# A change to a kernel

A Trainium2 kernel in Tile. Each change is traced through the code before it is run; then its result is given, and at the end why.

## The inputs

From the reference program:

~~~python
D_MODEL = 1024
BATCH = 1
SEQ = 256
DEPTH = 2
GRID_W = 64
CTX_LEN = 256
A_WIDTH = 512
A_GROUPS = 4
CHUNK = 128
MLA_HEADS = 8
QK_NOPE = 64
QK_ROPE = 32
V_DIM = 64
Q_RANK = 256
KV_RANK = 128
ROPE_BASE = 10000.0
Q_BLOCK = 128
C_WIDTH = 512
C_BLOCKS = 8
C_BLOCK_W = C_WIDTH // C_BLOCKS
CONV_W = 4
CONV_LEFT = 2
LRU_C = 8.0
N_BRANCH = 3
BRANCH_W = 512
OFF_AU = 0
OFF_AV = OFF_AU + A_WIDTH
OFF_CQ = OFF_AV + A_WIDTH
OFF_CKV = OFF_CQ + Q_RANK
OFF_KR = OFF_CKV + KV_RANK
OFF_CX = OFF_KR + QK_ROPE
OFF_CG = OFF_CX + C_WIDTH
OFF_GATE = OFF_CG + C_WIDTH
N_IN = OFF_GATE + N_BRANCH * D_MODEL
N_EXPERTS = 16
N_GROUPS = 4
EXPERTS_PER_GROUP = N_EXPERTS // N_GROUPS
TOP_K = 2
D_EXPERT = 512
ROUTED_SCALE = 2.5
EPS = 1e-6
kernel_name = 'hybrid_gated_mixer_moe_trunk'
~~~

The reference program's inputs, by name, type and shape:

~~~text
x: float32 [1, 256, 1024]
c: float32 [1, 1024]
ctx: float32 [1, 256, 1024]
c_ctx: float32 [1024]
w_ada: float32 [2, 1024, 6144]
b_ada: float32 [2, 6144]
w_in: float32 [2, 1024, 5536]
a_ln_g: float32 [2, 512]
a_ln_b: float32 [2, 512]
w_s: float32 [2, 4, 128, 128]
b_s: float32 [2, 4, 128]
q_norm_g: float32 [2, 256]
w_uq: float32 [2, 256, 768]
kv_norm_g: float32 [2, 128]
w_ukv: float32 [2, 128, 1024]
conv_w: float32 [2, 4, 512]
conv_b: float32 [2, 512]
w_r: float32 [2, 2, 8, 64, 64]
b_r: float32 [2, 2, 512]
w_i: float32 [2, 2, 8, 64, 64]
b_i: float32 [2, 2, 512]
lru_lambda: float32 [2, 2, 512]
w_br: float32 [2, 3, 512, 1024]
w_o: float32 [2, 1024, 1024]
ln1_g: float32 [2, 1024]
ln1_b: float32 [2, 1024]
w_router: float32 [1024, 16]
router_bias: float32 [16]
w_gate: float32 [2, 16, 1024, 512]
w_up: float32 [2, 16, 1024, 512]
w_down: float32 [2, 16, 512, 1024]
ln2_g: float32 [2, 1024]
ln2_b: float32 [2, 1024]
~~~

## The kernel

This version passes the check below. Parts that the changes do not touch are left out, as marked.

~~~python
import math
from contextlib import ExitStack
import numpy as np
import concourse.bass as bass
import concourse.tile as tile
from concourse import mybir
from concourse.bass import ds
import concourse._compat as _compat
def _quiet(msg, *args, **kwargs):
    pass
_compat.warn_once_per_call_stack = _quiet
_compat.log.warn_once_per_call_stack = _quiet
# ... lines 13 to 16 left out
F = mybir.dt.float32
FR = mybir.dt.float32r
# ... lines 19 to 24 left out
ET = mybir.EngineType
# ... lines 26 to 28 left out
NL = 2
EPS = 1e-6
ALPHA = (2.0 * NL) ** 0.25
# ... lines 32 to 53 left out
def build(tc, I, out, dbg=None):
    nc = tc.nc
    with ExitStack() as ctx:
        _body(ctx, tc, nc, I, out, dbg or {})
def _body(ctx, tc, nc, I, out, dbg):
    P = ctx.enter_context(tc.tile_pool(name="P", bufs=1))
    PG = ctx.enter_context(tc.tile_pool(name="PG", bufs=NPG))
    XP = ctx.enter_context(tc.tile_pool(name="XP", bufs=8))
    PS = ctx.enter_context(tc.tile_pool(name="PS", bufs=4, space=PSUM))
    DR = ctx.enter_context(tc.tile_pool(name="DR", bufs=1, space=DRAM))
    ctx.enter_context(tc.manual_schedule())
    pe, act, dve, pool, sp = nc.tensor, nc.scalar, nc.vector, nc.gpsimd, nc.sync
    def dump(name, src):
        if name in dbg:
            pool.dma_start(dbg[name], src)
    def acc():
        return PS.tile([128, 512], F, tag="acc", name="acc", bufs=4)
    def sd():
        return PS.tile([128, 512], F, tag="sd", name="sd", bufs=4)
    def page(dt=F):
        return PG.tile([128, 2048], dt, tag="pg", name="pg")
    def xtile():
        return XP.tile([128, 512], F, tag="x", name="x")
# ... lines 77 to 84 stand in the diff
    dve.memset(ones, 1.0)
    mhalf = P.tile([128, 8], F, name="mhalf")
    dve.memset(mhalf, -0.5)
    cond = P.tile([128, 8, 32], F, name="cond")
    dve.memset(cond, 0.0)
    craw = P.tile([128, 8, 2], F, name="craw")
    act.dma_start(craw, I["cond"])
    act.activation(cond[:, :, 0:2], craw, AF.Silu)
    wrt = P.tile([128, 8, 16], F, name="wrt")
    rbias = P.tile([128, 16], F, name="rbias")
    rope = P.tile([128, 256], F, name="rope")
    ramp = P.tile([128, 2, 16], F, name="ramp")
    pool.iota(ramp[:, 0], pattern=[[-1, 16]], base=16, channel_multiplier=0,
              allow_small_or_imprecise_dtypes=True)
    pool.iota(ramp[:, 1], pattern=[[32, 16]], base=0, channel_multiplier=0,
              allow_small_or_imprecise_dtypes=True)
    low = P.tile([128, 4, 4], F, name="low")
    pool.memset(low, 0.0)
# ... lines 103 to 148 stand in the diff
        for a, s in enumerate(srcs):
            dve.bn_stats(st[:, a, :], s)
        mv = P.tile([128, 4], F, tag="mv", name="mv", bufs=4)
        dve.bn_aggr(mv[:, 0:2], st)
        pool.tensor_scalar(mv[:, 2:3], mv[:, 1:2], EPS, None, op0=ALU.add)
        pool.tensor_tensor(mv[:, 2:3], mv[:, 2:3], mhalf[:, 0:1], op=ALU.pow)
# ... lines 155 to 172 stand in the diff
        return raw[:, 2 * (p % 2):2 * (p % 2) + 2, :]
    def load_page(key, src):
        streams[key] = []
        for a in range(src.shape[-1] // 2048):
            t = page()
            sp.dma_start(t, src[:, 2048 * a:2048 * a + 2048])
            streams[key].append(t)
    orders, lates, loaded = [], [], [0] * NL
    for l in range(NL):
        ada = [("ada", l, i, h) for i in range(2, 5) for h in range(2)]
        late = [("ada", l, 5, h) for h in range(2)]
        if l + 1 < NL:
            ada += late
            ada += [("ada", l + 1, 1, h) for h in range(2)]
            late = [("ada", l + 1, 0, h) for h in range(2)]
        else:
            ada, late = ada + late, []
        o = []
        for ch, n in zip(HEADS[l], ADAS[l]):
            o += [("in", ch)] + [ada.pop(0) for _ in range(n)]
        for kb in range(3):
            o += [("in", CH_G + 2 * kb)]
            if ada:
                o += [ada.pop(0)]
            o += [("br", kb, 0)]
            if ada:
                o += [ada.pop(0)]
            o += [("in", CH_G + 2 * kb + 1), ("br", kb, 1)]
            if kb < 2 and ada:
                o += [ada.pop(0)]
        assert not ada
        o += [("wo", 0), ("wo", 1)]
        orders.append(o)
        lates.append(late)
    def load_next(l):
# ... lines 208 to 211 left out
        if o[0] == "ada":
            load_page(o, I["wada"][o[1], 2 * o[2] + o[3]])
        else:
            src = I[{"in": "win", "br": "wbr", "wo": "wo"}[o[0]]][l, o[1]]
            load_page((l,) + o, src if o[0] != "br" else src[:, 2048 * o[2]:2048 * o[2] + 2048])
        return True
    def load_cols(l):
        cols = P.tile([128, NCOL], F, tag="cols", name="cols")
        pool.dma_start(cols, I["cols"][l])
        lc = P.tile([128, 6, 8], F, tag="lc", name="lc")
# ... lines 222 to 243 left out
    def h_pages():
        for n in ("hi", "lo"):
            H[n] = [page(FR).rearrange("p (k t) -> p k t", k=4) for _ in range(2)]
    for l in range(NL):
        first = l == 0
        tiles = (0, 1, 2, 3) if first else (2, 3)
        T = len(tiles)
        CAP = 512 if first else 256
# ... lines 252 to 258 stand in the diff
        if first:
            h_pages()
        hhi, hlo = H["hi"], H["lo"]
        aux = {}
        def fetch(nm):
            for n in (range(6) if nm == "b" else (6,)):
                aux[n] = k2("aux")
                pool.dma_start(aux[n], I["aux"][l, :, n * 512:(n + 1) * 512])
        def k2(name="k2", dt=F):
            return K2.tile([128, 512], dt, tag="k2", name=name)
        def w_uq(k, h):
            return aux[2 * k + h // 4][:, (h % 4) * 128:(h % 4) * 128 + 128]
        def split(raw, tiles=None):
            hi, lo = tiles or [WP.tile([128, 2, 512], FR, tag="w" + nm, name="w" + nm) for nm in ("hi", "lo")]
            act.activation(hi, raw, AF.Copy)
            dve.tensor_tensor(lo, raw, hi.bitcast(F), op=ALU.subtract)
# ... lines 275 to 283 left out
        def h_tok(k, i, s=None):
            s = s or slice(128 * i, 128 * i + 128)
            return hhi[k // 4][:, k % 4, s], hlo[k // 4][:, k % 4, s]
        def in_units(ch, idx, evac, channel_major=False, width=lambda i: slice(0, 512)):
            us = []
            state = {}
            for p in range(4):
                def prep(p=p):
                    state[p] = presplit.pop((l, ch, p), None) or split(in_raw(l, ch, p))
                def mm(p=p):
                    hi, lo = state.pop(p)
                    if p == 0:
                        state["ps"] = [acc() for _ in idx]
                    for n, i in enumerate(idx):
                        ps = state["ps"][n]
                        for kk in range(2):
                            k = 2 * p + kk
                            if channel_major:
                                s = slice(128 * i, 128 * i + 128)
# ... lines 303 to 308 left out
                us.append(Unit(prep, mm))
            return us
        ysplit = {}
        def br_units(kb, n, evac):
            us = []
            state = {}
            for p in range(2):
                def prep(p=p):
                    raw = streams[l, "br", kb, n][0].rearrange("p (k c) -> p k c", k=4)
                    state[p] = split(raw[:, 2 * p:2 * p + 2, :])
                def mm(p=p):
                    need(ORDERS[l][kb])
                    hi, lo = state.pop(p)
                    if p == 0:
                        state["ps"] = [acc() for _ in tiles]
                    for a, i in enumerate(tiles):
                        ps = state["ps"][a]
                        s = slice(128 * a, 128 * a + 128)
                        for kk in range(2):
                            k = 2 * p + kk
                            yh, yl = ysplit[ORDERS[l][kb]][k]
                            mm3(ps, (yh[:, s], yl[:, s]), (hi[:, kk, :], lo[:, kk, :]), k == 0, k == 3)
                        if p == 1:
                            evac(a, i, ps)
# ... lines 333 to 345 stand in the diff
        credit = {}
        def step(g):
            try:
                next(g[1])
# ... lines 350 to 365 left out
        qs = slice(0, 512) if first else slice(256, 512)
        cx, cg = {}, {}
        def ev_cx(n, i, ps):
            cx[i] = k2("cx")
            act.activation(cx[i], ps, AF.Copy)
# ... lines 371 to 373 left out
        def gen_c():
            xc = {}
            for c in range(4):
# ... lines 377 to 381 left out
                for k, o, i in ((0, slice(2, 256), slice(0, 254)), (1, slice(1, 256), slice(0, 255)),
                                (3, slice(0, 255), slice(1, 256))):
# ... lines 384 to 387 left out
            for d in range(2):
                for cc in ((0, 1, 2, 3),):
                    A, G, S = {}, {}, {}
                    for c in cc:
                        q = 4 * d + c
                        pr, pi = sd(), sd()
                        pe.matmul(pr, wbd[2 * d][:, 128 * c:128 * c + 128], xc[c], start=True, stop=True)
                        pe.matmul(pi, wbd[2 * d + 1][:, 128 * c:128 * c + 128], xc[c], start=True, stop=True)
                        S[c], G[c], A[c] = k2("S"), k2("G"), k2("A")
                        act.activation(S[c], pr, AF.Tanh, scale=0.5, bias=lc[:, 4, q:q + 1])
                        act.activation(G[c], pi, AF.Tanh, scale=0.5, bias=lc[:, 5, q:q + 1])
                        act.activation(A[c], S[c], AF.Exp, scale=lc[:, 3, q:q + 1], bias=lc[:, 3, q:q + 1])
# ... lines 400 to 402 left out
                        dve.tensor_tensor(a2, A[c], A[c], op=ALU.mult)
# ... lines 404 to 407 left out
                    for c in cc:
                        dve.tensor_tensor(G[c], G[c], S[c], op=ALU.mult)
                        if d == 0:
                            dve.tensor_tensor_scan(S[c], A[c], G[c], 0.0, op0=ALU.mult, op1=ALU.add)
                            rec[c] = S[c]
                        else:
                            dve.tensor_tensor_scan(S[c][:, 255::-1], A[c][:, 255::-1], G[c][:, 255::-1], 0.0,
# ... lines 415 to 437 left out
        def gen_a():
            gb, bb = k2("lnb"), k2("lnb")
# ... lines 440 to 457 left out
            for g in range(4):
                pt = sd()
# ... lines 460 to 471 left out
        ms = P.tile([128, 4, 2], F, tag="ms", name="ms")
# ... lines 473 to 477 left out
        def gen_b():
# ... lines 479 to 503 left out
            for b in range(2):
                pt = sd()
# ... lines 506 to 510 left out
            pt = sd()
# ... lines 512 to 516 left out
            pt = sd()
# ... lines 518 to 550 left out
            def scores(h):
                sm = P.tile([128, 2, 4], F, tag="sm", name="sm", bufs=2)
                bank = {}
# ... lines 554 to 562 left out
                mt = slice(0, 4) if first else slice(2, 4)
# ... lines 564 to 578 left out
            def ptrans(h):
                for n, g in enumerate(groups):
                    pt = sd()
                    for b in range(4):
                        s = slice(128 * b, 128 * b + 128)
                        pe.transpose(pt[:, s], Pr[h, g][:, s], ident)
                    PT[h, g] = k2("PT")
                    if n == 2:
                        act.activation(PT[h, g], pt, AF.Copy)
                    else:
                        dve.tensor_copy(PT[h, g], pt)
            ysplit[YB] = []
            def pv(hp):
                po = sd()
                for g in groups:
                    for a, i in enumerate(g):
                        nk = 4 if i >= 2 else 2
                        oc = 128 * (i if first else i - 2)
                        for b in range(nk):
                            for hh in range(2):
                                h = 2 * hp + hh
                                pb = 2 * a + b
                                pe.matmul(po[64 * hh:64 * hh + 64, oc:oc + 128], V[b][:, 64 * h:64 * h + 64],
                                          PT[h, g][:, 128 * pb:128 * pb + 128], start=b == 0, stop=b == nk - 1,
                                          skip_group_check=True)
                hi, lo = k2("yhi", FR), k2("ylo", FR)
                act.activation(hi[:, :NT], po[:, :NT], AF.Copy)
                dve.tensor_tensor(lo[:, :NT], po[:, :NT], hi[:, :NT].bitcast(F), op=ALU.subtract)
                ysplit[YB].append((hi, lo))
# ... lines 608 to 641 left out
        def gen_wo():
            for n in range(2):
                for k in range(8):
                    raw = streams[l, "wo", n][k // 4].rearrange("p (k c) -> p k c", k=4)[:, k % 4]
                    hi, lo = k2("wohi", FR), k2("wolo", FR)
                    act.activation(hi, raw, AF.Copy)
                    dve.tensor_tensor(lo, raw, hi.bitcast(F), op=ALU.subtract)
                    wosp[n, k] = (hi, lo)
# ... lines 650 to 660 stand in the diff
               CH_C0: (ev_c0, False, range(4), c0w),
               CH_AU: (ev_au, False, tiles), CH_AV: (ev_av, False, tiles)}
        units = []
        starts, fetches, ends = {}, {}, {}
        for o in orders[l]:
# ... lines 666 to 669 left out
            elif o[0] == "in":
                kb, n = divmod(o[1] - CH_G, 2)
                units += in_units(o[1], list(tiles), ev_gate)
                if (kb, n) == (2, 1):
                    starts[len(units)] = [("wo", gen_wo(), (("wo", 0), ("wo", 1)), 4)]
            elif o[0] == "br":
                units += br_units(o[1], o[2], ev_br(o[1], o[2]))
            elif o[0] == "ada":
                units.append(ada_unit(o[1:]))
        for n, (nm, g, y, chs) in enumerate((("c", gen_c, YC, (CH_CX, CH_CG)), ("b", gen_b, YB, (CH_C0,)),
                                             ("a", gen_a, YA, (CH_AU, CH_AV)))):
            at = max(ends[ch] for ch in chs) + STARTS[l][n]
            starts.setdefault(at, []).append((nm, g(), (y,), RATE[l][n]))
            if n:
                fetches.setdefault(max(at - FETCH[l][n - 1], 1 if not first else 3), []).append(nm)
        n0, ahead = 0, 0
        if first:
            stctx = ExitStack()
# ... lines 688 to 698 stand in the diff
                cxp.append(page())
                sp.dma_start(cxp[h], I["win"][0, CH_CX, :, 2048 * h:2048 * h + 2048])
# ... lines 701 to 708 stand in the diff
                    k = 4 * h + kk
                    hf[kk] = ST.tile([128, 512], F, tag="hf", name="hf", bufs=4)
                    dve.tensor_scalar(hf[kk][:, 0:256], xT[h][:, kk, 0:256], modc[:, 1, 1, k:k + 1],
                                      modc[:, 0, 1, k:k + 1], op0=ALU.mult, op1=ALU.add)
                    act.activation(hf[kk][:, 256:512], xT[h][:, kk, 256:512], AF.Identity,
                                   scale=modc[:, 1, 0, k:k + 1], bias=modc[:, 0, 0, k:k + 1])
                for kk in q:
                    act.activation(hhi[h][:, kk, :], hf[kk], AF.Copy)
                    dve.tensor_tensor(hlo[h][:, kk, :], hf[kk], hhi[h][:, kk, :].bitcast(F), op=ALU.subtract)
# ... lines 718 to 730 left out
            pool.dma_start(rope, I["rope"])
            pool.dma_start(wrt, I["wrt"])
            pool.dma_start(rbias, row_bc(I["rbias"], 0, 16))
# ... lines 734 to 736 left out
        K2 = mixctx.enter_context(tc.tile_pool(name=f"K2_{l}", bufs=K2N[l], reuse_waits="tile"))
        wbd = []
        for n in range(4):
            t = k2("wbd")
            pool.dma_start(t, I["wbd"][l, :, n * 512:(n + 1) * 512])
            wbd.append(t)
# ... lines 743 to 747 left out
        for n, un in enumerate(units):
            if n < n0:
                continue
            for nm in fetches.get(n, ()):
                fetch(nm)
            gens.extend(starts.get(n, ()))
            while ahead < min(n + 3, len(units)) and (ahead <= n + 1 or units[n + 1].free):
# ... lines 755 to 761 stand in the diff
        flo = [page(FR).rearrange("p (i c) -> p i c", i=2) for _ in range(T // 2)]
        lg = PS.tile([128, 512], F, tag="sd", name="lg", bufs=4)
        mT = {}
        def m_trans(i):
            mT[i] = []
            for h in range(2):
                pt = sd()
                for c in range(4):
                    pe.transpose(pt[:, 128 * c:128 * c + 128], M[i, h][:, 128 * c:128 * c + 128], ident)
                hi, lo = k2("mhi", FR), k2("mlo", FR)
                act.activation(hi, pt, AF.Copy, scale=0.5)
                dve.scalar_tensor_tensor(lo, pt, 0.5, hi.bitcast(F), op0=ALU.mult, op1=ALU.subtract)
                mT[i].append((hi, lo))
            if first:
# ... lines 776 to 782 stand in the diff
        ytile = {}
        def o_mm(i):
            ytile[i] = []
            for n in range(2):
                need(("wo", n))
                ps = acc()
                for k in range(8):
                    s = slice(128 * (k % 4), 128 * (k % 4) + 128)
                    hi, lo = mT[i][k // 4]
                    mm3(ps, (hi[:, s], lo[:, s]), wosp[n, k], k == 0, k == 7)
                ytile[i].append(ps)
        def ln1(a, i):
            m = 1 if i < 2 else 0
            for n in range(2):
                t = k2("t")
                dve.tensor_tensor(t, ytile[i][n], bc[m, "g1", n], op=ALU.mult)
                dve.scalar_tensor_tensor(X[i][n], X[i][n], ALPHA, t, op0=ALU.mult, op1=ALU.add)
            mv = norm_stats(X[i], None, K2)
            neg_mu_rstd(mv)
            for n in range(2):
                act.activation(X[i][n], X[i][n], AF.Identity, scale=mv[:, 2:3], bias=mv[:, 3:4])
# ... lines 804 to 810 stand in the diff
                dve.tensor_tensor(fr[:, n], fr[:, n], bc[m, "B", n], op=ALU.add)
                act.activation(fhi[a // 2][:, a % 2, 512 * n:512 * n + 512], fr[:, n], AF.Copy)
        def fsplit(a, i):
            for n in range(2):
                s = slice(512 * n, 512 * n + 512)
                dve.tensor_tensor(flo[a // 2][:, a % 2, s], fraw[i][:, n], fhi[a // 2][:, a % 2, s].bitcast(F),
                                  op=ALU.subtract)
        late = []
        def route(a, i):
            m = 1 if i < 2 else 0
            fT = []
            for n in range(2):
                pt = sd()
                for c in range(4):
                    pe.transpose(pt[:, 128 * c:128 * c + 128], X[i][n][:, 128 * c:128 * c + 128], ident)
                t = k2("fT")
                for c in range(4):
                    k, cs = 4 * n + c, slice(128 * c, 128 * c + 128)
                    if n == 0 or a < T - 1:
                        act.activation(t[:, cs], pt[:, cs], AF.Identity, scale=modc[:, 1, m, k:k + 1],
                                       bias=modc[:, 0, m, k:k + 1])
                    else:
                        dve.tensor_scalar(t[:, cs], pt[:, cs], modc[:, 1, m, k:k + 1], modc[:, 0, m, k:k + 1],
                                          op0=ALU.mult, op1=ALU.add)
                fT.append(t)
            for k in range(8):
                pe.matmul(lg[:, 16 * a:16 * a + 16], fT[k // 4][:, 128 * (k % 4):128 * (k % 4) + 128], wrt[:, k, :],
                          start=k == 0, stop=k == 7, skip_group_check=True)
        m_trans(tiles[0])
        for a, i in enumerate(tiles):
# ... lines 841 to 851 left out
            if a == T - 2:
                for o in lates[l]:
                    load_page(o, I["wada"][o[1], 2 * o[2] + o[3]])
                    late.append(ada_unit(o[1:]))
# ... lines 856 to 865 left out
        def R(n):
            return rt[:, n, :W16].rearrange("p (t e) -> p t e", e=16)
        def Rg(n, w=4):
            return rt[:, n, :W16].rearrange("p (t g e) -> p t g e", t=T, g=4)
        s_, sel, m1, m2, t0, t1 = R(0), R(1), R(2), R(3), R(4), R(5)
        rx = k2("rx")
        rs = P.tile([128, 4, 4, 4], F, tag="rs", name="rs")
        act.activation(s_, lg[:, :W16].rearrange("p (t e) -> p t e", e=16), AF.Tanh, scale=0.5)
        dve.scalar_tensor_tensor(sel, s_, 0.5, rbias[:, None, :].to_broadcast([128, T, 16]), op0=ALU.mult, op1=ALU.add)
        def pairs(dst, src, op):
            dve.tensor_tensor(dst[:, :, 0:3], src[:, :, 0:1].to_broadcast([128, 4 * T, 3]), src[:, :, 1:4], op=op)
            dve.tensor_tensor(dst[:, :, 3:5], src[:, :, 1:2].to_broadcast([128, 4 * T, 2]), src[:, :, 3:1:-1], op=op)
            dve.tensor_tensor(dst[:, :, 5], src[:, :, 2], src[:, :, 3], op=op)
        sg4 = rt[:, 1, :W16].rearrange("p (q e) -> p q e", e=4)
        sums = rt[:, 4:6, :].rearrange("p a b -> p (a b)")[:, 0:24 * T].rearrange("p (q k) -> p q k", k=6)
# ... lines 881 to 894 left out
        dve.tensor_tensor(ahead_[1], ahead_[1], low[:, None, :, :].to_broadcast(wide), op=ALU.mult)
        dve.tensor_tensor(ahead_[0], ahead_[0], ahead_[1], op=ALU.add)
        rk = rt[:, 6, :W16].rearrange("p (q e) -> p q e", e=4)
        dve.tensor_reduce(rk, ahead_[0], axis=AX.X, op=ALU.add)
        mb = P.tile([128, 4, 16], BF, tag="mb", name="mb")
        mb4 = mb[:, :T].rearrange("p t (g e) -> p (t g) e", e=4)
        dve.scalar_tensor_tensor(mb4, rk, 1.5, gm.rearrange("p t g -> p (t g)")[:, :, None].to_broadcast([128, 4 * T, 4]),
                                 op0=ALU.is_lt, op1=ALU.mult)
        NC = 24
        cls = P.tile([128, 4, NC], BF, tag="cls", name="cls")
# ... lines 905 to 909 left out
        pc = sd()
        for a in range(T):
            pe.matmul(pc[:, 128:128 + NC], ones, cls[:, a, :], start=a == 0, stop=a == T - 1, skip_group_check=True)
        for a in range(T):
            for b in range(a + 1):
                pe.matmul(pc[:, NC * a:NC * a + NC], tri if b == a else ones, cls[:, b, :], start=b == 0, stop=b == a,
                          skip_group_check=True)
        n6 = P.tile([128, NC], F, tag="n6", name="n6")
        p6 = P.tile([128, NC], F, tag="p6", name="p6")
        one = P.tile([128, NC], F, tag="one", name="one")
        dve.memset(one, 1.0)
        dve.tensor_copy(n6, pc[:, 128:128 + NC])
        dve.tensor_tensor_scan(p6, one, n6, 0.0, op0=ALU.mult, op1=ALU.add)
        dve.tensor_tensor(p6, p6, n6, op=ALU.subtract)
        place = rt[:, 4:6, :].rearrange("p a b -> p (a b)")[:, 0:T * NC].rearrange("p (t c) -> p t c", c=NC)
        dve.tensor_tensor(place, pc[:, :T * NC].rearrange("p (t c) -> p t c", c=NC),
                          p6[:, None, :].to_broadcast([128, T, NC]), op=ALU.add)
        dve.tensor_tensor(place, place, cls[:, :T], op=ALU.mult)
        pos = P.tile([128, 4], F, tag="pos", name="pos")
# ... lines 929 to 932 left out
        PB = moe.enter_context(tc.tile_pool(name=f"PB_{l}", bufs=NPB, reuse_waits="tile"))
        xg_ctx = ExitStack()
        W2 = xg_ctx.enter_context(tc.tile_pool(name=f"W2_{l}", bufs=2, reuse_waits="tile"))
        XG = xg_ctx.enter_context(tc.tile_pool(name=f"XG_{l}", bufs=1, reuse_waits="tile"))
# ... lines 937 to 939 left out
        ring = [(e, nm, h) for e in ORDER for nm, h in (("wg", 0), ("wu", 0), ("wg", 1), ("wu", 1), ("wd", 0), ("wd", 1))]
# ... lines 941 to 945 left out
        def feed(upto):
            while fed[0] < min(upto, len(ring)):
                n = fed[0]
                e, nm, h = ring[n]
                t = pbpage() if kinds[n % NPAGE] == "pb" else page()
                sp.dma_start(t, I[nm][l, e, :, 2048 * h:2048 * h + 2048])
                streams[l, nm, e, h] = t
                fed[0] += 1
        oh = pbpage(FR)[:, :T * CAP].rearrange("p (a c) -> p a c", c=CAP)
        feed(len(early))
        xs_ = [W2.tile([128, 8, 128], F, tag="xs", name="xs") for _ in range(2)]
        xo = W2.tile([128, 8, 128], F, tag="xo", name="xo", bufs=1)
# ... lines 958 to 960 left out
        pool.memset(XgT[:, :, CAP:], 0.0)
        for a in range(T):
            dve.tensor_scalar(oh[:, a, :], io, pos[:, a:a + 1], None, op0=ALU.is_equal)
        gb = []
# ... lines 965 to 971 stand in the diff
        RR = (CAP - M0) // 64
        n4, p4 = n6.rearrange("p (g k) -> p g k", k=6), p6.rearrange("p (g k) -> p g k", k=6)
        cnt = W2.tile([128, 8, 16], F, name="cnt", bufs=1)
        tot, nA, a0, b0_ = (cnt[:, n].rearrange("p (g e) -> p g e", e=4) for n in range(4))
# ... lines 976 to 979 left out
        dve.tensor_tensor(nA[:, :, 0], p4[:, :, 3], p4[:, :, 0], op=ALU.subtract)
# ... lines 981 to 986 left out
        ci = W2.tile([1, 2 + 3 * 10, 16], I32, name="ci", bufs=1)
        cf = xs_[0].rearrange("p a b -> p (a b)")[0:1, 0:640].rearrange("p (n b e) -> p n b e", n=4, b=10)
        for b, (r0, Mb) in enumerate(blocks):
# ... lines 990 to 992 left out
        dve.tensor_tensor(cf[:, 2, :NB], cnt[0:1, 2, None, :].to_broadcast(wide), cf[:, 0, :NB], op=ALU.add)
        dve.tensor_scalar(ci[:, 22:22 + NB], cf[:, 2, :NB], float(CAP), None, op0=ALU.min)
        dve.tensor_tensor(cf[:, 0, :NB], cnt[0:1, 1, None, :].to_broadcast(wide), cf[:, 0, :NB], op=ALU.subtract)
        dve.scalar_tensor_tensor(ci[:, 2:2 + NB], cf[:, 0, :NB], 0.0, cf[:, 1, :NB], op0=ALU.max, op1=ALU.min)
        dve.tensor_scalar(cf[:, 3, :NB], cf[:, 0, :NB], 0.0, None, op0=ALU.min)
        dve.tensor_tensor(cf[:, 3, :NB], cnt[0:1, 3, None, :].to_broadcast(wide), cf[:, 3, :NB], op=ALU.subtract)
        dve.tensor_scalar(ci[:, 12:12 + NB], cf[:, 3, :NB], float(CAP), None, op0=ALU.min)
        dve.tensor_copy(ci[:, 0], cnt[0:1, 0])
        for k in range(8):
            ps = acc()
            s = slice(128 * k, 128 * k + 128)
# ... lines 1004 to 1006 left out
            act.activation(XgT[:, k, 0:CAP], ps[:, :CAP], AF.Copy)
        wt = P.tile([128, 2, 4], F, tag="wt", name="wt")
        yif = P.tile([128, 2, 4], F, tag="yif", name="yif")
        yii = P.tile([128, 2, 4], U32, tag="yii", name="yii")
        cmp = W2.tile([128, 16, 8], F, name="cmp", bufs=1)
        def rows():
            dve.tensor_scalar(s_, s_, 0.5, 0.5, op0=ALU.mult, op1=ALU.add)
            rk = rt[:, 6, :W16].rearrange("p (t e) -> p t e", e=16)
            for c, m in ((0, m1), (1, m2)):
                dve.scalar_tensor_tensor(m, rk, float(c), mb[:, :T], op0=ALU.is_equal, op1=ALU.mult)
# ... lines 1017 to 1024 left out
            dve.tensor_tensor(cmp[:, :, :RR], cnt[:, 4, :, None].to_broadcast([128, 16, RR]),
                              ramp[:, 1, None, :RR].to_broadcast([128, 16, RR]), op=ALU.is_gt)
            dve.tensor_reduce(cnt[:, 4], cmp[:, :, :RR], axis=AX.X, op=ALU.add)
            dve.tensor_tensor_scan(cnt[:, 5], one[:, 0:16], cnt[:, 4], 0.0, op0=ALU.mult, op1=ALU.add)
            dve.tensor_tensor(cnt[:, 5], cnt[:, 5], cnt[:, 4], op=ALU.subtract)
# ... lines 1030 to 1032 left out
            dve.scalar_tensor_tensor(cnt[:, 7], cnt[:, 5], float(M0), cnt[:, 6], op0=ALU.subtract, op1=ALU.subtract)
            dve.tensor_tensor(cnt[:, 4], cnt[:, 1], cnt[:, 2], op=ALU.add)
            dve.tensor_tensor(cnt[:, 4], cnt[:, 4], cnt[:, 3], op=ALU.subtract)
# ... lines 1036 to 1039 left out
            dve.tensor_tensor(sel, sel, cnt[:, 4, None, :].to_broadcast([128, T, 16]), op=ALU.mult)
# ... lines 1041 to 1082 left out
        def up(e, b, ks):
# ... lines 1084 to 1087 left out
            N = 1024 // ng
            for k in ks:
                for j in range(ng):
                    w = wg if j < ng // 2 else wu
                    c = (j % (ng // 2)) * N
                    pe.matmul(gu[Mb * j:Mb * j + Mb, :N], xv[:, k, 0:Mb], w[k // 4][:, k % 4, c:c + N],
                              start=k == 0, stop=k == 7, skip_group_check=True)
        def gate(e, b):
            gu, hh = bufs_of(e, b)[0:2]
            N = 8 * blocks[b][1]
            act.activation(hh[:, :N], gu[0:64, :N], AF.Silu)
            dve.tensor_tensor(hh[:, :N], hh[:, :N], gu[64:128, :N], op=ALU.mult)
        def turn(e, b):
            _, hh, pt, _, hT, _ = bufs_of(e, b)
            w = 4 * blocks[b][1]
            o = 64 if b else 0
            for c in range(w // 64):
                pe.transpose(pt[:, 64 * c:64 * c + 64], hh[:, 128 * c:128 * c + 128], ident[o:o + 64, o:o + 64])
            act.activation(hT[:, :w], pt[:, :w], AF.Copy)
        def down(e, b):
            r0, Mb = blocks[b]
            ng = 128 // Mb
            N = 1024 // ng
            _, _, _, yp, hT, y = bufs_of(e, b)
            wd = [streams[l, "wd", e, h].rearrange("p (k c) -> p k c", k=2) for h in range(2)]
            hT3 = hT.rearrange("p (a b) -> p a b", b=64)
            for f in range(4):
# ... lines 1115 to 1119 left out
                for j in range(ng):
                    pe.matmul(yp[Mb * j:Mb * j + Mb, :N], lt, wd[f // 2][:, f % 2, N * j:N * j + N],
                              start=f == 0, stop=f == 3, skip_group_check=True)
            for j in range(ng):
                src, dst = yp[Mb * j:Mb * j + Mb, :N], y[:, N * j:N * j + N]
                if j % 2:
                    dve.tensor_copy(dst, src)
                else:
                    act.activation(dst, src, AF.Copy)
            if b == 0:
                rows = slice(e * M0, e * M0 + Mb)
            else:
                rows = ds(nc.values_load(ci[0:1, 1, e:e + 1], engines=[ET.Pool], min_val=1024,
                                         max_val=2048 - (r0 - M0) - Mb) + (r0 - M0), Mb)
            st = pool.dma_start(ys[rows, :], y)
            for o in stores:
                tc.declare_no_dep(st.ins, o.ins, reason="other rows")
            stores.append(st)
# ... lines 1138 to 1156 left out
                before()
        bp, bt, B2 = [], [], {}
        def b2(key, rows, m):
            if not bt:
                bp.append(pbpage().rearrange("p (a c) -> p a c", c=512))
# ... lines 1162 to 1168 stand in the diff
                dve.tensor_copy(B2[key], ps)
# ... lines 1170 to 1181 stand in the diff
        for q in range(RES[l], 2 * T):
            residual(q)
        rows()
        gate(ORDER[0], 0)
        for q, e in enumerate(ORDER):
# ... lines 1187 to 1201 left out
            over(e, 1, v)
            feed(NPAGE + 6 * (q + 1))
            if q < PIPE[l]:
                up(ORDER[q + 1], 0, range(8))
                gate(ORDER[q + 1], 0)
# ... lines 1207 to 1213 stand in the diff
        dgp, hq = pbpage(), pbpage().rearrange("p (a c) -> p a c", c=512)
        dg = {}
        for a in range(T):
            for c in range(2):
                o = 128 * (2 * a + c)
                dg[a, c] = dgp[:, o:o + 128]
                dve.tensor_scalar(dg[a, c], ident, wt[:, c, a:a + 1], None, op0=ALU.mult)
        if first:
            ch = HEADS[1][0]
            for p in range(PRE):
                w = pbpage(FR).rearrange("p (n k c) -> p n k c", n=2, k=2)
                presplit[1, ch, p] = split(in_raw(1, ch, p), (w[:, 0], w[:, 1]))
        yg = {}
        for i in ((2, 3, 0, 1) if first else tiles):
            a = tiles.index(i)
            for c in range(2):
                t = CB.tile([128, D], F, tag="yg", name="yg", bufs=2 * T)
# ... lines 1231 to 1236 left out
        def comb(a, i):
            m = 1 if i < 2 else 0
            for n in range(2):
                ps = sd()
# ... lines 1241 to 1243 left out
                dve.tensor_tensor(t, ps, B2["g2", m, n], op=ALU.mult)
# ... lines 1245 to 1248 left out
        def norm(a, i):
            m = 1 if i < 2 else 0
            for n in range(2):
                x = X[i][n]
                act.activation(x, x, AF.Identity, scale=mv[i][:, 2:3], bias=mv[i][:, 3:4])
                if not first:
                    dve.tensor_tensor(x, x, B2["ln2_g", n], op=ALU.mult)
                    pool.tensor_tensor(x, x, B2["ln2_b", n], op=ALU.add)
                    sp.dma_start(out[128 * a:128 * a + 128, 512 * n:512 * n + 512], x)
        def turned(a, i):
            m = 1 if i < 2 else 0
            for n in range(2):
                pt, h = sd(), hq[:, 2 * (a % 2) + n, :]
                for c in range(4):
                    pe.transpose(pt[:, 128 * c:128 * c + 128], X[i][n][:, 128 * c:128 * c + 128], ident)
                for c in range(4):
                    k, cs = 4 * n + c, slice(128 * c, 128 * c + 128)
                    if c < TA:
                        act.activation(h[:, cs], pt[:, cs], AF.Identity, scale=modc[:, 1, m, k:k + 1],
                                       bias=modc[:, 0, m, k:k + 1])
                    else:
                        dve.tensor_scalar(h[:, cs], pt[:, cs], modc[:, 1, m, k:k + 1], modc[:, 0, m, k:k + 1],
# ... lines 1271 to 1274 left out
                act.activation(hi, h3, AF.Copy)
                dve.tensor_tensor(lo, h3, hi.bitcast(F), op=ALU.subtract)
# ... lines 1277 to 1283 left out
        if first:
            for i in (2, 3):
                for n in range(2):
                    pool.tensor_tensor(X[i][n], X[i][n], B2["ln2_g", n], op=ALU.mult)
                    pool.tensor_tensor(X[i][n], X[i][n], B2["ln2_b", n], op=ALU.add)
# ... lines 1289 to 1297 stand in the diff
def _ktile(w):
    *b, k, n = w.shape
    return np.moveaxis(w.reshape(*b, k // 128, 128, n), -3, -2)
def layout(x, c, ctx, c_ctx, w_ada, b_ada, w_in, a_ln_g, a_ln_b, w_s, b_s, q_norm_g, w_uq, kv_norm_g, w_ukv,
           conv_w, conv_b, w_r, b_r, w_i, b_i, lru_lambda, w_br, w_o, ln1_g, ln1_b, w_router, router_bias,
           w_gate, w_up, w_down, ln2_g, ln2_b):
    z = lambda *s: np.zeros(s, np.float32)
    A = {}
    X = np.concatenate([ctx[0], x[0]], axis=0)
# ... lines 1307 to 1316 stand in the diff
    ch = [w_in[:, :, 1440:1952], w_in[:, :, 1952:2464], c0, w_in[:, :, 0:512], w_in[:, :, 512:1024]]
    for kb in range(3):
        for n in range(2):
            o = [2464 + ORDERS[l][kb] * 1024 + n * 512 for l in range(NL)]
            ch.append(np.stack([w_in[l, :, o[l]:o[l] + 512] for l in range(NL)]))
    A["win"] = np.stack([_ktile(t).reshape(NL, 128, 4096) for t in ch], axis=1)
    wb = np.stack([w_br[l, list(ORDERS[l])] for l in range(NL)]).reshape(NL, 3, 4, 128, 2, 512)
    A["wbr"] = wb.transpose(0, 1, 3, 4, 2, 5).reshape(NL, 3, 128, 4096)
    A["wo"] = w_o.reshape(NL, 8, 128, 2, 512).transpose(0, 3, 2, 1, 4).reshape(NL, 2, 128, 4096)
    uq = w_uq.reshape(NL, 256, 8, 96)
    rp = uq[..., 64:].reshape(NL, 256, 8, 2, 2, 8)[..., ::-1, :].reshape(NL, 256, 8, 32)
    uq = np.concatenate([uq, rp], axis=-1).reshape(NL, 2, 128, 1024).transpose(0, 2, 1, 3).reshape(NL, 128, 2048)
    ukv = w_ukv.reshape(NL, 128, 8, 128)
    ws = w_s.transpose(0, 3, 1, 2).reshape(NL, 128, 512)
    A["aux"] = np.concatenate([uq, ukv[..., :64].reshape(NL, 128, 512), ukv[..., 64:].reshape(NL, 128, 512), ws],
                              axis=-1)
    bd = z(NL, 128, 2, 2, 4, 128)
    for n, w in enumerate((w_r, w_i)):
        for b in range(8):
            o = 64 * (b % 2)
            bd[:, o:o + 64, :, n, b // 2, o:o + 64] = w[:, :, b].transpose(0, 2, 1, 3)
    A["wbd"] = bd.reshape(NL, 128, 2048)
    col = lambda a: a.reshape(NL, -1, 128).transpose(0, 2, 1)
    A["cols"] = np.concatenate([
# ... lines 1341 to 1350 stand in the diff
    A["wrt"] = _ktile(w_router)
    inv = np.float32(10000.0) ** (-np.arange(8, dtype=np.float32) / np.float32(8))
    t = np.arange(256)
    tab = z(128, 256)
# ... lines 1355 to 1360 left out
    A["rope"] = tab
    return {k: np.ascontiguousarray(A[k], dtype=np.float32) for k in SHAPES}
def program(dbg=()):
    import concourse.bacc as bacc
    nc = bacc.Bacc("TRN2", target_bir_lowering=False, num_devices=1)
    I = {k: nc.dram_tensor("in_" + k, s, F, kind="ExternalInput").ap() for k, s in SHAPES.items()}
    out = nc.dram_tensor("out", (256, D), F, kind="ExternalOutput").ap()
    dd = {k: nc.dram_tensor(k, s, F, kind="ExternalOutput").ap() for k, s in dbg}
    with tile.TileContext(nc) as tc:
        build(tc, I, out, dd)
    return nc
def kernel(**inputs):
# ... lines 1373 to 1376 left out
    return r.results[0]["out"].reshape(1, 256, D)
~~~

## The check

Each version is built for the chip and then run in the instruction-level simulator with its race detector on. The run must end, and the outputs must be finite and agree with the reference within bounds. A version can fail by a data race, a semaphore race, a deadlock, NaN or inf, wrong values, a read of memory that it has not written, or a refusal by the build. The simulator fills memory that was never written with NaN and refuses most reads of bytes that still belong to an earlier tile. Tile gives a tile its slot at its first write; tiles of one tag take their slots in the order in which the code first writes them, while other ready work may be reordered; a deadlock over slots is found when the kernel is built.

## Change 1, to the kernel above

~~~diff
--- before.py
+++ after.py
@@ -77,8 +77,9 @@
     rt = P.tile([128, 10, 64], F, name="rt")
     jp = rt[:, 0:2, :].rearrange("p a b -> p (a b)").bitcast(I32)
     pool.iota(jp, pattern=[[1, 128]], base=0, channel_multiplier=-1)
-    ident = P.tile([128, 128], F, name="ident")
-    dve.tensor_scalar(ident, jp, 0.0, None, op0=ALU.is_equal)
+    identr = P.tile([128, 128], FR, name="identr")
+    ident = identr.bitcast(F)
+    dve.tensor_scalar(identr, jp, 0.0, None, op0=ALU.is_equal)
     tri = P.tile([128, 128], BF, name="tri")
     dve.tensor_scalar(tri, jp, 0.0, None, op0=ALU.is_gt)
     ones = P.tile([128, 128], BF, name="ones")
@@ -103,46 +104,36 @@
     for j in range(1, 4):
         pool.memset(low[:, j, 0:j], 1.0)
     modc = P.tile([128, 2, 2, 8], F, name="modc")
-    modb = P.tile([128, 4, 2, 128], F, name="modb")
-    moda = P.tile([128, 2, 2, 128], F, name="moda")
-    pick = P.tile([128, 2, 4, 128], F, name="pick")
-    pool.memset(pick, 0.0)
-    for j in range(4):
-        pool.memset(pick[32 * j:32 * j + 1, 0, j, :], 1.0)
-        pool.memset(pick[32 * j:32 * j + 2, 1, j, :], 1.0)
-    pool.tensor_tensor(pick[:, 1], pick[:, 1], pick[:, 0], op=ALU.subtract)
+    MA, MB, MC = (P.tile([128, 512], F, name="row" + n) for n in "abc")
+    ROWS = {2: (MA, 0), 5: (MA, 1), 3: (MB, 0), 0: (MB, 1), 4: (MC, 0), 1: (MC, 1)}
     ys = DR.tile([2048, D], F, name="ys")
     def bcast(dst, src_ap):
         pool.dma_start(dst, src_ap)
     def row_bc(t, off, n):
         return bass.AP(tensor=t.tensor, offset=t.offset + off, ap=[[0, 128], [1, n]])
-    def spread(ps, rows, m):
-        for j in range(4):
-            pe.matmul(ps[:, 128 * j:128 * j + 128], pick[:, m, j, :], rows,
-                      start=True, stop=True)
-    def ada_mm(l, i, h, src):
+    def part(s):
+        return slice(64 * s, 64 * s + 64)
+    def spread(ps, rows, s, j, m=0):
+        r = 64 * s + 32 * j + m
+        if isinstance(rows, tuple):
+            one = identr[part(s), r:r + 1].to_broadcast([64, 128])
+            pe.matmul(ps, one, rows[0][part(s)], start=True, stop=False)
+            pe.matmul(ps, one, rows[1][part(s)], start=False, stop=True)
+        else:
+            pe.matmul(ps, ident[part(s), r:r + 1].to_broadcast([64, 128]), rows[part(s)], start=True, stop=True)
+    def load_bias(l, i):
+        t, s = ROWS[i]
+        pool.dma_start(t[part(s)], I["bada"][l, i])
+    def ada_half(i, h, srcs):
+        t, s = ROWS[i]
         ps = sd()
-        for k in range(8):
+        for q in range(2):
             for j in range(4):
-                pe.matmul(ps[32 * j:32 * j + 32, :128], cond[:, k, :], src(j, k),
-                          start=k == 0, stop=k == 7, skip_group_check=True)
-        return ps
-    def load_bias(l, i, h):
-        bt = P.tile([128, 128], F, tag="bada", name="bada", bufs=2)
-        pool.dma_start(bt, I["bada"][l, i, h])
-        return bt
-    def ada_fin(l, i, h, ps, bt, K2=None, tag="st"):
-        if i >= 2 or l > 0:
-            mt = modb[:, i - 2, h, :] if i >= 2 else moda[:, i, h, :]
-            dve.tensor_tensor(mt, ps[:, :128], bt, op=ALU.add)
-            return
-        mt = K2.tile([128, 128], F, tag=tag, name="mt")
-        dve.tensor_tensor(mt, ps[:, :128], bt, op=ALU.add)
-        pt = sd()
-        pe.transpose(pt[:, :128], mt, ident)
-        dve.tensor_scalar(modc[:, i, :, 4 * h:4 * h + 4],
-                          pt[:, :128].rearrange("p (j r) -> p r j", r=32)[:, 0:2, :],
-                          1.0 if i == 1 else 0.0, None, op0=ALU.add)
+                pe.matmul(ps[32 * j:32 * j + 32, :], cond[:, 4 * h + 2 * q + j // 2, :],
+                          srcs[q][:, j // 2, 512 * (j % 2):512 * (j % 2) + 512],
+                          start=q == 0, stop=q == 1, skip_group_check=True)
+        for k in range(2):
+            dve.tensor_tensor(t[part(s)], t[part(s)], ps[64 * k:64 * k + 64, :], op=ALU.add)
     def norm_stats(srcs, key, K2):
         n = len(srcs)
         st = P.tile([128, n, 6], F, tag="bst", name="bst", bufs=2)
@@ -155,18 +146,20 @@
         return mv
     def neg_mu_rstd(mv):
         dve.scalar_tensor_tensor(mv[:, 3:4], mv[:, 0:1], -1.0, mv[:, 2:3], op0=ALU.mult, op1=ALU.mult)
-    def fold(a, b, g, o):
-        t = rt[:, 0:4, :].rearrange("p (h a) b -> p h (a b)", h=2)
-        dve.scalar_tensor_tensor(t, a, 1.0, o, op0=ALU.add, op1=ALU.mult)
-        dve.tensor_tensor(b, b, t, op=ALU.add)
-        dve.scalar_tensor_tensor(a, a, 1.0, g, op0=ALU.add, op1=ALU.mult)
-    def columns(rows, bank):
-        for i in range(2):
+    def fold(s, ln):
+        p = part(s)
+        t = rt[p, 0:8, :].rearrange("p a b -> p (a b)")
+        dve.scalar_tensor_tensor(t, MC[p], 1.0, ln[p, 1], op0=ALU.add, op1=ALU.mult)
+        dve.tensor_tensor(MB[p], MB[p], t, op=ALU.add)
+        dve.scalar_tensor_tensor(MC[p], MC[p], 1.0, ln[p, 0], op0=ALU.add, op1=ALU.mult)
+    def columns(s, bank):
+        p = part(s)
+        for i, t in enumerate((MB, MC)):
             pt = bank()
-            for n in range(2):
-                pe.transpose(pt[:, 128 * n:128 * n + 128], rows[:, i, n, :], ident)
-            dve.tensor_copy(modc[:, i].rearrange("p r (h j) -> p r h j", h=2),
-                            pt[:, 0:256].rearrange("p (h j r) -> p r h j", h=2, r=32)[:, 0:2])
+            for c in range(4):
+                pe.transpose(pt[:, 64 * c:64 * c + 64], t[p, 128 * c:128 * c + 128], ident[p, p])
+            dve.tensor_copy(modc[:, i].rearrange("p m (j c) -> p m j c", j=2),
+                            pt[:, 0:256].rearrange("p (c j r) -> p r j c", c=4, j=2)[:, 0:2])
     streams, presplit = {}, {}
     def in_raw(l, ch, p):
         raw = streams[l, "in", ch][p // 2].rearrange("p (k n) -> p k n", k=4)
@@ -252,7 +245,7 @@
         M0 = 64
         if not first:
             cols, lc = nextcols
-        lnv = P.tile([128, 4, 2, 128], F, tag="lnv", name="lnv")
+        lnv = P.tile([128, 2, 512], F, tag="lnv", name="lnv")
         pool.dma_start(lnv, I["lnv"][l])
         mixctx = ExitStack()
         WP = mixctx.enter_context(tc.tile_pool(name=f"W_{l}", bufs=2, reuse_waits="tile"))
@@ -333,13 +326,11 @@
                 us.append(Unit(prep, mm))
             return us
         def ada_unit(a):
-            bt = []
             def prep():
-                bt.append(load_bias(*a))
+                if a[2] == 0:
+                    load_bias(*a[:2])
             def mm():
-                t = [h.rearrange("p (j k c) -> p j k c", j=2, k=8) for h in streams[("ada",) + a]]
-                ps = ada_mm(*a, lambda j, k: t[j // 2][:, j % 2, k, :])
-                ada_fin(*a, ps, bt[0])
+                ada_half(*a[1:], [t.rearrange("p (k c) -> p k c", k=2) for t in streams[("ada",) + a]])
             return Unit(prep, mm, True)
         done = set()
         gens = []
@@ -650,11 +641,18 @@
                     yield
                 done.add(("wo", n))
         bc = {}
+        msplit = {}
         def load_bc(m):
+            if not msplit:
+                for nm, t, tag in (("A", MC, "whi"), ("B", MB, "whi"), ("g1", MA, "wlo")):
+                    w = WP.tile([128, 2, 512], FR, tag=tag, name="ms")
+                    msplit[nm] = (w[:, 0], w[:, 1])
+                    act.activation(w[0:64, 0], t[0:64], AF.Copy)
+                    dve.tensor_tensor(w[0:64, 1], t[0:64], w[0:64, 0].bitcast(F), op=ALU.subtract)
             for n in range(2):
-                for nm, i in (("A", 2), ("B", 1), ("g1", 0)):
+                for nm in ("g1", "A", "B"):
                     ps = sd()
-                    spread(ps, modb[:, i, n, :], m)
+                    spread(ps, msplit[nm], 0, n, m)
                     bc[m, nm, n] = k2("bc")
                     act.activation(bc[m, nm, n], ps, AF.Copy)
         evs = {CH_CX: (ev_cx, True, range(4)), CH_CG: (ev_cg, True, range(4), lambda i: qs),
@@ -688,11 +686,11 @@
             ST = stctx.enter_context(tc.tile_pool(name="ST", bufs=4))
             t_ada, xT, cxp = {}, [], []
             b0 = ST.tile([128, 2, 2, 128], F, name="b0", bufs=1)
-            sp.dma_start(b0, I["bada"][0, 0:2].rearrange("i h p c -> p i h c"))
+            sp.dma_start(b0, I["bada0"].rearrange("i h p c -> p i h c"))
             for h in range(2):
                 for i in (1, 0):
                     t = ST.tile([128, 4096], F, tag="adaw", name="adaw", bufs=3)
-                    sp.dma_start(t, I["wada"][0, 2 * i + h])
+                    sp.dma_start(t, I["wada0"][2 * i + h])
                     t_ada[i, h] = t.rearrange("p (j k c) -> p j k c", j=4, k=8)
                 xT.append(ST.tile([128, 4, 512], F, tag="xT", name="xT", bufs=2))
                 sp.dma_start(xT[h], I["xT"][:, 4 * h:4 * h + 4])
@@ -701,8 +699,17 @@
             streams[0, "in", CH_CX] = cxp
             loaded[0] = 1
             def ada0(i, h):
-                ps = ada_mm(0, i, h, lambda j, k: t_ada[i, h][:, j, k, :])
-                ada_fin(0, i, h, ps, b0[:, i, h, :], ST)
+                ps, pt = sd(), sd()
+                for k in range(8):
+                    for j in range(4):
+                        pe.matmul(ps[32 * j:32 * j + 32, :128], cond[:, k, :], t_ada[i, h][:, j, k, :],
+                                  start=k == 0, stop=k == 7, skip_group_check=True)
+                mt = ST.tile([128, 128], F, tag="st", name="mt")
+                dve.tensor_tensor(mt, ps[:, :128], b0[:, i, h, :], op=ALU.add)
+                pe.transpose(pt[:, :128], mt, ident)
+                dve.tensor_scalar(modc[:, i, :, 4 * h:4 * h + 4],
+                                  pt[:, :128].rearrange("p (j r) -> p r j", r=32)[:, 0:2, :],
+                                  1.0 if i == 1 else 0.0, None, op0=ALU.add)
             def modulate(h, q):
                 hf = {}
                 for kk in q:
@@ -755,7 +762,7 @@
                 units[ahead].prep()
                 ahead += 1
             if n == len(units) - 3:
-                fold(modb[:, 2], modb[:, 1], lnv[:, 0], lnv[:, 1])
+                fold(0, lnv)
             un.mm()
             advance()
         fhi = [page(FR).rearrange("p (i c) -> p i c", i=2) for _ in range(T // 2)]
@@ -776,7 +783,7 @@
                 X[i] = [xtile(), xtile()]
                 for n in range(2):
                     pool.dma_start(X[i][n], I["xtk"][:, i, 512 * n:512 * n + 512])
-        columns(modb[:, 1:3], sd)
+        columns(0, sd)
         load_bc(1 if first else 0)
         if first:
             dve.tensor_scalar(rbias, rbias, 0.5, None, op0=ALU.add)
@@ -804,7 +811,7 @@
         fraw = {}
         def fmod(a, i):
             m = 1 if i < 2 else 0
-            fr = WP.tile([128, 2, 512], F, tag="whi", name="fraw")
+            fr = WP.tile([128, 2, 512], F, tag="wlo", name="fraw")
             fraw[i] = fr
             for n in range(2):
                 dve.tensor_tensor(fr[:, n], X[i][n], bc[m, "A", n], op=ALU.mult)
@@ -965,7 +972,7 @@
         for n in range(2):
             for v in range(2):
                 gb.append(sd())
-                spread(gb[-1], lnv[:, v, n, :], 0)
+                spread(gb[-1], lnv[:, v], 0, n)
         blocks = [(0, 64), (64, 32), (96, 32)]
         blocks += [(128, 32), (160, 32)] + [(r, 64) for r in range(192, CAP, 64)] if first else [(128, 64), (192, 64)]
         NB = len(blocks)
@@ -1162,7 +1169,7 @@
                 bt.extend(bp[-1][:, a, :] for a in range(4))
             B2[key] = bt.pop(0)
             ps = sd() if len(B2) % 2 else acc()
-            spread(ps, rows, m)
+            spread(ps, rows, 1, key[-1], m)
             if len(B2) % 2:
                 act.activation(B2[key], ps, AF.Copy)
             else:
@@ -1170,12 +1177,12 @@
         def load_b2():
             for m in ((1, 0) if first else (0,)):
                 for n in range(2):
-                    b2(("g2", m, n), modb[:, 3, n, :], m)
+                    b2(("g2", m, n), MA, m)
             if first:
-                columns(moda, acc)
+                columns(1, acc)
             for n in range(2):
-                b2(("ln2_g", n), lnv[:, 2, n, :], 0)
-                b2(("ln2_b", n), lnv[:, 3, n, :], 0)
+                b2(("ln2_g", n), lnv[:, 0], 0)
+                b2(("ln2_b", n), lnv[:, 1], 0)
         for e in ORDER[:2]:
             take(e, 0)
         up(ORDER[0], 0, range(8))
@@ -1207,7 +1214,7 @@
         if first:
             load_next(l + 1)
             load_next(l + 1)
-            fold(moda[:, 1], moda[:, 0], lnv[:, 2], lnv[:, 3])
+            fold(1, lnv)
         load_b2()
         xg_ctx.close()
         CB = moe.enter_context(tc.tile_pool(name=f"CB_{l}", bufs=1, reuse_waits="tile"))
@@ -1289,9 +1296,9 @@
         moe.close()
 SHAPES = {
     "xT": (128, 8, 512), "xtk": (128, 4, 1024), "cond": (128, 8, 2), "wada": (NL, 12, 128, 4096),
-    "bada": (NL, 6, 2, 128, 128), "win": (NL, 11, 128, 4096), "wbr": (NL, 3, 128, 4096), "wo": (NL, 2, 128, 4096),
+    "bada0": (2, 2, 128, 128), "wada0": (4, 128, 4096), "bada": (NL, 6, 64, 512), "win": (NL, 11, 128, 4096), "wbr": (NL, 3, 128, 4096), "wo": (NL, 2, 128, 4096),
     "aux": (NL, 128, 3584), "wbd": (NL, 128, 2048), "cols": (NL, 128, NCOL), "a_ln_g": (NL, 512),
-    "a_ln_b": (NL, 512), "lnv": (NL, 128, 4, 2, 128),
+    "a_ln_b": (NL, 512), "lnv": (NL, 128, 2, 512),
     "wg": (NL, NE, 128, 4096), "wu": (NL, NE, 128, 4096), "wd": (NL, NE, 128, 4096), "wrt": (128, 8, 16),
     "rbias": (16,), "rope": (128, 256),
 }
@@ -1307,10 +1314,14 @@
     A["xT"] = X.T.reshape(8, 128, 512).transpose(1, 0, 2)
     A["xtk"] = X.reshape(4, 128, 1024).transpose(1, 0, 2)
     A["cond"] = np.stack([c[0].reshape(8, 128).T, c_ctx.reshape(8, 128).T], axis=-1)
-    A["wada"] = w_ada.reshape(NL, 8, 128, 12, 4, 128).transpose(0, 3, 2, 4, 1, 5).reshape(NL, 12, 128, 4096)
-    ba = z(NL, 6, 2, 4, 32, 128)
-    ba[:, :, :, :, 0:2, :] = b_ada.reshape(NL, 6, 2, 4, 1, 128)
-    A["bada"] = ba.reshape(NL, 6, 2, 128, 128)
+    A["wada0"] = w_ada[0, :, 0:2048].reshape(8, 128, 4, 4, 128).transpose(2, 1, 3, 0, 4).reshape(4, 128, 4096)
+    A["wada"] = w_ada.reshape(NL, 2, 4, 128, 6, 1024).transpose(0, 4, 1, 3, 2, 5).reshape(NL, 12, 128, 4096)
+    ba = z(2, 2, 4, 32, 128)
+    ba[:, :, :, 0:2, :] = b_ada[0, 0:2048].reshape(2, 2, 4, 1, 128)
+    A["bada0"] = ba.reshape(2, 2, 128, 128)
+    ba = z(NL, 6, 2, 32, 512)
+    ba[:, :, :, 0:2, :] = b_ada.reshape(NL, 6, 2, 1, 512)
+    A["bada"] = ba.reshape(NL, 6, 64, 512)
     kr = w_in[:, :, 1408:1440]
     krs = kr.reshape(NL, 1024, 2, 2, 8)[:, :, :, ::-1].reshape(NL, 1024, 32)
     c0 = np.concatenate([w_in[:, :, 1024:1408], kr, krs, z(NL, 1024, 64)], axis=-1)
@@ -1341,10 +1352,10 @@
         conv_w.reshape(NL, 4, 4, 128).transpose(0, 3, 2, 1).reshape(NL, 128, 16), col(conv_b), col(b_r), col(b_i),
         col(lru_lambda), col(q_norm_g), col(kv_norm_g), col(b_s)], axis=-1)
     A.update(a_ln_g=a_ln_g, a_ln_b=a_ln_b, rbias=router_bias)
-    ln = z(NL, 4, 32, 4, 2, 128)
+    ln = z(NL, 2, 2, 32, 2, 512)
     for n, v in enumerate((ln1_g, ln1_b, ln2_g, ln2_b)):
-        ln[:, :, 0:2, n] = v.reshape(NL, 2, 4, 1, 128).transpose(0, 2, 3, 1, 4)
-    A["lnv"] = ln.reshape(NL, 128, 4, 2, 128)
+        ln[:, n // 2, :, 0:2, n % 2] = v.reshape(NL, 2, 1, 512)
+    A["lnv"] = ln.reshape(NL, 128, 2, 512)
     A["wg"] = _ktile(w_gate).reshape(NL, NE, 128, 4096)
     A["wu"] = _ktile(w_up).reshape(NL, NE, 128, 4096)
     A["wd"] = _ktile(w_down).reshape(NL, NE, 128, 4096)
~~~

### Trace

1. Hunks in order.
- `ident` becomes an F view of a new FR tile `identr`.
- `modb`, `moda`, `pick` give way to `MA`, `MB`, `MC` [128,512]; `ROWS` maps ada index to (tile, half); new `spread`, `load_bias`, `ada_half` (tag `sd`).
- `fold` and `columns` work on one 64-partition half; scratch is `rt[p, 0:8]`.
- `lnv` becomes [128,2,512].
- `ada_unit` loads the bias at h=0 only.
- `load_bc` splits rows into FR hi/lo in tags `whi`, `whi`, `wlo`.
- Start-up reads `bada0`, `wada0`; `ada_mm` and `ada_fin` are inlined in `ada0`.
- Callers become `fold(0)`, `columns(0)`.
- `fraw` moves from `whi` to `wlo`.
- `gb`, `b2`, `load_b2`, `fold(1)`, `columns(1)` use the new rows.
- Host layouts change.

2. `ada_half` arithmetic. `wada[l, 2i+h]` holds [p, kk(4), 1024] with k=4h+kk; `load_page` cuts it into pages q with kk=2q,2q+1. For h=0, q=0: j=0 uses k=0, columns 0:512; j=1 k=0, 512:1024; j=2 k=1, 0:512; j=3 k=1, 512:1024. The last call, h=1, q=1, j=3, has cond index 4+2+1=7 and `srcs[1][:, 1, 512:1024]`, k=7. Quadrant j accumulates over q; `start=q == 0` clears bits only in its own quadrant, as the Trainium skill's page "PSUM — Partial Sum Buffer" gives the zero region. Quadrants 0,1 hold even k and 2,3 odd k, so adding `ps[0:64]` and `ps[64:128]` gives row 32n+m = column half n, condition m. `bada` has (2,32,512) with rows 0:2 filled: the same layout.

3. Are those adds legal? `t[part(s)]` is both output and the one SBUF input; `ps` is the one PSUM input. The partition shift of 64 lies between SBUF and PSUM, and the start-partition comparison concerns SBUF inputs only. All 128 partitions × 512 columns of `ps` are written, since `cond` has M=32 with zeros beyond column 1.

4. Who writes each half before its read? `load_bias` overwrites `t[part(s)]` at h=0, and the list has h=0 before h=1 for each i. Could an early prep overwrite rows still needed? Layer 0 loads i=2,3,4,5, then (1,1) into `MC[64:128]`, late (1,0) into `MB[64:128]`; no earlier data sits in those halves. Layer 1 preps for i=2..5 are traced after layer 0's `load_b2`, and Tile orders the DMA behind those reads. In layer 1 `MB`/`MC` are read only on 0:64 and `MA[64:128]` after i=5. The order list places every ada unit ahead of its last `in` and `br` entries (`assert not ada`), so i=3,4 finish before `fold(0)` at `len(units) - 3`; the unit order is unchanged by the diff.

5. `fold`. a=`MC` (scale), b=`MB` (shift); `ln[p,0]` gain, `ln[p,1]` bias. Host: `ln[:, n // 2, :, 0:2, n % 2]`, so half 0 is ln1 and half 1 ln2; the two scalar indices are plain integers, and the target (NL,2,2,512) takes (NL,2,1,512) by broadcast. All SBUF operands start at partition 64s. Scratch grows from `rt[:, 0:4]` to rows 0:8. Is `rt` live at `fold(1)`? `rows()` runs before the expert loop and leaves `wt`, `yif`, `yii` in their own tiles; the printed code after `fold(1, lnv)` reads `wt` and not `rt`. At `fold(0)` routing has not begun.

6. `columns`. Each transpose takes [64,128] to `pt[:, 64c:64c+64]`; column 64c+32j+r is chunk k=4j+c. `(c j r)` with r=32, sliced 0:2, lands in `modc[:, i]` as m, j, c: k=4j+c. For s=1 input and `ident[64:128, 64:128]` both start at 64, the form `turn` uses with o=64. All four transposes of a bank use one row tile. i=0 is shift, i=1 folded scale, as `route` and `turned` expect.

7. `spread`. r=64s+32j+m; column r of the identity on `part(s)` has its one at partition r, broadcast to 128 columns, so every output row is row r. For `b2(("g2", 1, 1))`: r=64+32+1=97, in `MA[64:128]`, columns 512:1024 for ctx. `key[-1]` is n for all keys. `gb` uses s=0, r=0 or 32: ln1. Output is one full bank. Both operands share a start partition. Is a zero-step stationary operand allowed? The Trainium skill does not say; its page "TensorE: Matmul & The Clock Gate" limits the column step for fast weight load to −1023..1024, which includes 0. For FR pairs with K=64, M=128, the FR tiles are written under FR names by `act.activation` and `dve.tensor_tensor`; `identr` is written as FR by `dve.tensor_scalar`, and 0/1 survive any rounding. This stays an open build risk.

8. Slots of `WP`, bufs=2. `load_bc` first writes A (`whi`), B (`whi`), g1 (`wlo`). Earlier `whi`/`wlo` tiles belong to the `split` of units whose `mm` are all traced earlier, so they free. `msplit` lives until the last `load_bc`. In layer 0 `load_bc(1)` comes first; `load_bc(0)` is in the left-out lines 841–865. While it is pending, both `whi` slots are held, and no printed code asks for `whi` again in the layer. `fraw` now has one `wlo` slot besides g1's.

9. Does `fraw` deadlock on that single slot? `fraw[0]` takes the free slot. `fraw[1]` needs either `fsplit(0)` done or g1 released by `load_bc(0)`. Its first writer is `dve.tensor_tensor(fr[:, n], ...)`, and `fsplit` is also on DVE under `manual_schedule`. A cycle needs `fmod(1)` traced before both `fsplit(0)` and the g1 spreads of `load_bc(0)`, with those depending on it. g1's last readers are PE matmuls needing `sd` slots. The order of these calls is left out, so no cycle follows from the printed lines. In layer 1 `load_bc(0)` runs once, g1 frees at once, and `fraw` has two slots. In `load_bc`, g1 is spread first, which releases `wlo` earliest.

10. Unwritten bytes. Only `w[0:64]` is written, and `rows[0][part(0)]` reads only 0:64. The unused rows are finite: zero from `cond` and bias, with `lnv` zero there, so 0×value gives no NaN.

11. Start-up. `wada0` = (i,h merged as 4 column groups of 512)[p, j, k, c], the old layout for indices 0..3; `bada0` matches. `ps, pt = sd(), sd()` are first written in that order. `ada_half` never touches `wada[0, 0:4]`.

12. Space in `P`, bytes per partition. Removed: 4096+2048+4096+1024=11264. Added: 3×2048=6144; `lnv` stays 4096. The pool shrinks by 5120; `WP` tags keep their size.

13. Weighing. Layouts, indices and first writes agree on every traced trip. No fault is certain. Two possibilities remain: a build refusal of the broadcast stationary operand (step 7), and a slot cycle on `wlo` in layer 0 (step 9), whose deciding lines are left out. The riskiest new data access is the bias DMA into a live row tile, closed by `if a[2] == 0: load_bias(*a[:2])` with disjoint halves in `ROWS`. The version is expected to pass.

Verdict before the run: it passes the check (chance of passing: 66 in 100).

### Result

The version passed the check.

## Why change 1 passed

A near version deadlocked:

~~~text
DeadlockException: Deadlock detected!
Tile mb_4024 (needed by I-4025, InstTensorScalarPtr from kernel.py::908) is waiting for a slot of tag 'mb' (without tag= or offset=, a tile's tag is its name) of pool 'P' (bufs=1); all of that tag's slots are held by mb_99.
If the tiles on a line above must be live at the same time, raise bufs= for their tag or give some of them another tag.
  line 1386, in kernel: nc = program()
  line 1380, in program: with tile.TileContext(nc) as tc:
~~~

From that version to this one:

~~~diff
--- before.py
+++ after.py
@@ -105,5 +105,5 @@
         pool.memset(low[:, j, 0:j], 1.0)
     modc = P.tile([128, 2, 2, 8], F, name="modc")
-    MA, MB, MC = (P.tile([128, 512], F, name="m" + n) for n in "abc")
+    MA, MB, MC = (P.tile([128, 512], F, name="row" + n) for n in "abc")
     ROWS = {2: (MA, 0), 5: (MA, 1), 3: (MB, 0), 0: (MB, 1), 4: (MC, 0), 1: (MC, 1)}
     ys = DR.tile([2048, D], F, name="ys")
~~~

The fragile place is the naming of the new row tiles: `MA, MB, MC = (P.tile([128, 512], F, name="row" + n) for n in "abc")`. The rule comes from the message: without `tag=` or `offset=`, a tile's tag is its name. Pool `P` has `bufs=1`, so a tag owns one slot unless its `tile()` call gives another `bufs=`, which neither the rows nor the mask do.

In the near version `"m" + n` names `MB` "mb", which is the tag of the routing mask `mb = P.tile([128, 4, 16], BF, tag="mb", name="mb")`. `MB` is allocated once for both layers. It is first written before routing (`load_bias`, i=3) and is still used after routing by `fold(1, lnv)`, by `columns(1, acc)` and again in layer 1, up to `columns(0, sd)` and `load_bc`. The holder `mb_99` in the message is that tile. The mask `mb_4024`, whose first writer is the `dve.scalar_tensor_tensor(mb4, rk, 1.5, ...)` (I-4025), waits for a slot that `MB` keeps past that point. The deadlock was raised on building the `tile.TileContext`, so no program came out.

The mask line also stands in the passing kernel. There the rows carry the tags "rowa", "rowb" and "rowc", which no other printed tile of `P` uses, so "mb" is shared only by the two layers' masks, one after the other.

The pass is a simulator result; the zero-step stationary operand in `spread` on a chip is not run.

The trace in hindsight. Steps 2 to 7, on layouts and first writes, carried the forecast; 7, 97, 11264, 6144 and 5120 recount correctly. The trace missed the risk that the near version shows: step 1 lists `MA`, `MB`, `MC` without their tags, and steps 8 and 9 count slots only in `WP`, so no step compares the new names with `tag="mb"` in `P`. Steps 5 (whether `rt` is live), 8 and 9 (order of `load_bc(0)`, `fmod`, `fsplit`) rested on left-out lines, and step 7 on unknown builder behaviour. The result settles both doubts of step 13 for the check: the build accepts the broadcast stationary operand, and `wlo` forms no cycle.

To carry over. When a change adds a long-lived tile without `tag=` to a `bufs=1` pool, spell out its name, above all a computed one such as `"m" + n`, and compare it with every tag and name already used in that pool.
